# Second RMS norm, router input and split of h: transposing the unnormalised residual and applying the row scale afterwards

A Trainium2 kernel in raw Bass, reviewed for correctness before it was run.

## The reference

~~~python
import math
import jax, jax.numpy as jnp
from jax import lax
import numpy as np
D_MODEL = 1024
BATCH = 1
SEQ = 256
DEPTH = 1
CHUNK = 64
D_MIX = D_MODEL
D_GMLP = D_MIX // 2
GMLP_GROUPS = 4
GMLP_GROUP_W = D_GMLP // GMLP_GROUPS
SGU_BLOCK = 128
D_DIFF = D_MIX - D_GMLP
DIFF_HEADS = 4
DIFF_QK_DIM = D_DIFF // DIFF_HEADS // 2
DIFF_V_DIM = 2 * DIFF_QK_DIM
Q_BLOCK = 128
REL_BUCKETS = 32
REL_MAX_DIST = 128
N_EXPERTS = 32
TOP_K = 4
D_EXPERT = D_MODEL
SWIGLU_ALPHA = 1.702
SWIGLU_LIMIT = 7.0
MOE_BLOCK = 256
NORM_EPS = 1e-5
NEG_INF = -1e30
D_IN = 2 * D_GMLP + 2 * D_DIFF + DIFF_HEADS * DIFF_V_DIM
kernel_name = 'hybrid_gmlp_diffattn_moe'
F32 = jnp.float32
def rms_norm(x, g):
    xf = x.astype(F32)
    y = xf * lax.rsqrt(jnp.mean(xf * xf, axis=-1, keepdims=True) + NORM_EPS)
    return (y * g.astype(F32)).astype(x.dtype)
def layer_norm(x, g, b):
    xf = x.astype(F32)
    mu = jnp.mean(xf, axis=-1, keepdims=True)
    xc = xf - mu
    y = xc * lax.rsqrt(jnp.mean(xc * xc, axis=-1, keepdims=True) + NORM_EPS)
    return (y * g.astype(F32) + b.astype(F32)).astype(x.dtype)
def rel_bucket(rel):
    nb = REL_BUCKETS // 2
    max_exact = nb // 2
    side = jnp.where(rel > 0, nb, 0)
    n = jnp.abs(rel)
    nf = jnp.maximum(n, 1).astype(F32)
    large = max_exact + (jnp.log(nf / max_exact) / math.log(REL_MAX_DIST / max_exact)
                         * (nb - max_exact)).astype(jnp.int32)
    large = jnp.minimum(large, nb - 1)
    return side + jnp.where(n < max_exact, n, large)
def gmlp_sgu(z, ln_g, ln_b, w_s, b_s):
    B, S = z.shape[0], z.shape[1]
    u, v = jnp.split(z, 2, axis=-1)
    v = layer_norm(v, ln_g, ln_b)
    n_blk = S // SGU_BLOCK
    v = v.reshape(B, n_blk, SGU_BLOCK, GMLP_GROUPS, GMLP_GROUP_W)
    pos = jnp.arange(SGU_BLOCK)
    mask = (pos[None, :] // CHUNK) <= (pos[:, None] // CHUNK)
    w = jnp.where(mask[None], w_s, 0)
    sv = jnp.einsum('gij,bnjgc->bnigc', w, v) + b_s.T[None, None, :, :, None]
    return u * sv.reshape(B, S, D_GMLP)
def diff_attention(q, k, v, rel_table, lam, subln_g, lam_init):
    B, S = q.shape[0], q.shape[1]
    n_blk = S // Q_BLOCK
    scale = DIFF_QK_DIM ** -0.5
    qb = q.reshape(B, n_blk, Q_BLOCK, DIFF_HEADS, 2, DIFF_QK_DIM).transpose(1, 0, 3, 4, 2, 5)
    kt = k.transpose(0, 2, 3, 1, 4)
    vt = v.transpose(0, 2, 1, 3)
    kpos = jnp.arange(S)
    def block(args):
        qblk, bi = args
        qpos = bi * Q_BLOCK + jnp.arange(Q_BLOCK)
        rel = kpos[None, :] - qpos[:, None]
        bias = rel_table[rel_bucket(rel)].astype(F32).transpose(2, 0, 1)
        visible = (kpos[None, :] // CHUNK) <= (qpos[:, None] // CHUNK)
        logits = jnp.einsum('bhmqd,bhmkd->bhmqk', qblk, kt).astype(F32) * scale + bias[None, :, None]
        logits = jnp.where(visible, logits, NEG_INF)
        p = jax.nn.softmax(logits, axis=-1)
        attn = p[:, :, 0] - lam * p[:, :, 1]
        return jnp.einsum('bhqk,bhkd->bhqd', attn.astype(v.dtype), vt)
    o = lax.map(block, (qb, jnp.arange(n_blk)))
    o = o.transpose(1, 0, 3, 2, 4).reshape(B, S, DIFF_HEADS, DIFF_V_DIM)
    o = rms_norm(o, subln_g) * (1.0 - lam_init)
    return o.reshape(B, S, D_DIFF)
def moe(h, router_w, router_b, w1, b1, w2, b2):
    B, S, D = h.shape
    n = B * S
    hf = h.reshape(n, D)
    logits = (hf @ router_w + router_b).astype(F32)
    top_v, top_e = lax.top_k(logits, TOP_K)
    gate = jax.nn.softmax(top_v, axis=-1).astype(h.dtype)
    nk = n * TOP_K
    e_flat = top_e.reshape(nk).astype(jnp.int32)
    tok_flat = jnp.arange(nk, dtype=jnp.int32) // TOP_K
    g_flat = gate.reshape(nk)
    order = jnp.argsort(e_flat)
    e_sorted = e_flat[order]
    counts = jax.ops.segment_sum(jnp.ones((nk,), jnp.int32), e_flat, num_segments=N_EXPERTS)
    starts = jnp.cumsum(counts) - counts
    padded = (counts + MOE_BLOCK - 1) // MOE_BLOCK * MOE_BLOCK
    pad_end = jnp.cumsum(padded)
    pad_start = pad_end - padded
    dest = pad_start[e_sorted] + jnp.arange(nk, dtype=jnp.int32) - starts[e_sorted]
    n_blocks = -(-nk // MOE_BLOCK) + N_EXPERTS
    cap = n_blocks * MOE_BLOCK
    row_tok = jnp.zeros((cap,), jnp.int32).at[dest].set(tok_flat[order])
    row_gate = jnp.zeros((cap,), h.dtype).at[dest].set(g_flat[order])
    block_start = jnp.arange(n_blocks, dtype=jnp.int32) * MOE_BLOCK
    block_exp = jnp.minimum(jnp.sum(pad_end[None, :] <= block_start[:, None], axis=1),
                            N_EXPERTS - 1).astype(jnp.int32)
    def expert_block(args):
        tok, gt, e = args
        a = hf[tok] @ w1[e] + b1[e]
        a_glu = jnp.minimum(a[:, ::2], SWIGLU_LIMIT)
        a_lin = jnp.clip(a[:, 1::2], -SWIGLU_LIMIT, SWIGLU_LIMIT)
        act = a_glu * jax.nn.sigmoid(SWIGLU_ALPHA * a_glu) * (a_lin + 1)
        return (act @ w2[e] + b2[e]) * gt[:, None]
    out = lax.map(expert_block, (row_tok.reshape(n_blocks, MOE_BLOCK),
                                 row_gate.reshape(n_blocks, MOE_BLOCK), block_exp))
    y = jnp.zeros((n, D), h.dtype).at[row_tok].add(out.reshape(cap, D))
    return y.reshape(B, S, D)
def setup_inputs(seed: int = 0) -> dict:
    key = jax.random.key(seed)
    ks = jax.random.split(key, 24)
    nrm = lambda k, shape: jax.random.normal(k, shape, F32)
    L = DEPTH
    return {
        'x': nrm(ks[0], (BATCH, SEQ, D_MODEL)),
        'rel_bias_table': 0.5 * nrm(ks[1], (REL_BUCKETS, DIFF_HEADS)),
        'mix_norm_g': 1.0 + 0.02 * nrm(ks[2], (L, D_MODEL)),
        'w_in': nrm(ks[3], (L, D_MODEL, D_IN)) * D_MODEL ** -0.5,
        'sgu_ln_g': 1.0 + 0.02 * nrm(ks[4], (L, D_GMLP)),
        'sgu_ln_b': 0.02 * nrm(ks[5], (L, D_GMLP)),
        'sgu_w': nrm(ks[6], (L, GMLP_GROUPS, SGU_BLOCK, SGU_BLOCK)) * SGU_BLOCK ** -0.5,
        'sgu_b': 1.0 + 0.1 * nrm(ks[7], (L, GMLP_GROUPS, SGU_BLOCK)),
        'gmlp_out_g': 1.0 + 0.02 * nrm(ks[8], (L, D_GMLP)),
        'lambda_q1': 0.1 * nrm(ks[9], (L, DIFF_QK_DIM)),
        'lambda_k1': 0.1 * nrm(ks[10], (L, DIFF_QK_DIM)),
        'lambda_q2': 0.1 * nrm(ks[11], (L, DIFF_QK_DIM)),
        'lambda_k2': 0.1 * nrm(ks[12], (L, DIFF_QK_DIM)),
        'diff_subln_g': 1.0 + 0.02 * nrm(ks[13], (L, DIFF_V_DIM)),
        'w_out': nrm(ks[14], (L, D_MIX, D_MODEL)) * D_MIX ** -0.5,
        'ffn_norm_g': 1.0 + 0.02 * nrm(ks[15], (L, D_MODEL)),
        'router_w': nrm(ks[16], (L, D_MODEL, N_EXPERTS)) * D_MODEL ** -0.5,
        'router_b': 0.01 * nrm(ks[17], (L, N_EXPERTS)),
        'w_mlp1': nrm(ks[18], (L, N_EXPERTS, D_MODEL, 2 * D_EXPERT)) * D_MODEL ** -0.5,
        'b_mlp1': 0.01 * nrm(ks[19], (L, N_EXPERTS, 2 * D_EXPERT)),
        'w_mlp2': nrm(ks[20], (L, N_EXPERTS, D_EXPERT, D_MODEL)) * D_EXPERT ** -0.5,
        'b_mlp2': 0.01 * nrm(ks[21], (L, N_EXPERTS, D_MODEL)),
        'final_norm_g': 1.0 + 0.02 * nrm(ks[22], (D_MODEL,)),
    }
def reference(x, rel_bias_table, mix_norm_g, w_in, sgu_ln_g, sgu_ln_b, sgu_w, sgu_b, gmlp_out_g,
              lambda_q1, lambda_k1, lambda_q2, lambda_k2, diff_subln_g, w_out, ffn_norm_g,
              router_w, router_b, w_mlp1, b_mlp1, w_mlp2, b_mlp2, final_norm_g):
    B, S = x.shape[0], x.shape[1]
    for l in range(DEPTH):
        h = rms_norm(x, mix_norm_g[l])
        proj = h @ w_in[l]
        z, q, k, v = jnp.split(proj, [2 * D_GMLP, 2 * D_GMLP + D_DIFF, 2 * D_GMLP + 2 * D_DIFF], axis=-1)
        g_out = gmlp_sgu(jax.nn.gelu(z, approximate=False), sgu_ln_g[l], sgu_ln_b[l], sgu_w[l], sgu_b[l])
        g_out = rms_norm(g_out, gmlp_out_g[l])
        lam_init = 0.8 - 0.6 * math.exp(-0.3 * l)
        lam = (jnp.exp(jnp.sum(lambda_q1[l].astype(F32) * lambda_k1[l].astype(F32)))
               - jnp.exp(jnp.sum(lambda_q2[l].astype(F32) * lambda_k2[l].astype(F32))) + lam_init)
        d_out = diff_attention(q.reshape(B, S, DIFF_HEADS, 2, DIFF_QK_DIM),
                               k.reshape(B, S, DIFF_HEADS, 2, DIFF_QK_DIM),
                               v.reshape(B, S, DIFF_HEADS, DIFF_V_DIM),
                               rel_bias_table, lam, diff_subln_g[l], lam_init)
        x = x + jnp.concatenate([g_out, d_out], axis=-1) @ w_out[l]
        x = x + moe(rms_norm(x, ffn_norm_g[l]), router_w[l], router_b[l],
                    w_mlp1[l], b_mlp1[l], w_mlp2[l], b_mlp2[l])
    return rms_norm(x, final_norm_g)
_drawn_inputs = setup_inputs
def setup_inputs(seed=0):
    import zlib
    import numpy as np
    out = dict(_drawn_inputs(seed))
    spreads = {}
    factors = {'sgu_ln_g': 9.859,
     'sgu_ln_b': 24.857,
     'lambda_q1': 3.291,
     'lambda_k1': 7.332,
     'diff_subln_g': 12.237,
     'router_b': 10.609,
     'b_mlp1': 29.171,
     'b_mlp2': 21.78,
     'final_norm_g': 22.656,
     'gmlp_out_g': 10.293,
     'lambda_k2': 8.654,
     'sgu_b': 3.602,
     'ffn_norm_g': 3.864}
    for name, (base, spread) in spreads.items():
        noise = np.random.default_rng([zlib.crc32(name.encode()), seed]).standard_normal(out[name].shape)
        drawn = base * np.exp(spread * noise) if base else spread * noise
        out[name] = __import__('jax').numpy.asarray(drawn.astype(out[name].dtype))
    for name, factor in factors.items():
        out[name] = (out[name] * factor).astype(out[name].dtype)
    return out
~~~

## The kernel before

This version passed the check below.

Parts that the change does not touch are left out, as marked.

~~~python
import math
import numpy as np
import concourse.bass as bass
from concourse import mybir
from contextlib import ExitStack
TOKENS, D = 256, 1024
P = 128
TT = TOKENS // P
KC = D // P
GM = 512
GROUPS = 4
HEADS, QK = 4, 64
BUCKETS, MAX_DIST = 32, 128
EXPERTS, TOP_K = 32, 4
SLOTS = 64
MAX_EXTRA = (TOKENS * TOP_K - 1) // SLOTS
EPS = 1e-5
LIMIT, ALPHA = 7.0, 1.702
LAM_INIT = 0.8 - 0.6 * math.exp(0.0)
MASKED = -1e30
REL = 384
def bucket_onehot():
# ... lines 23 to 31 left out
def hybrid_block_kernel(nc, a, out):
    f32, bf16, i32, u32 = mybir.dt.float32, mybir.dt.bfloat16, mybir.dt.int32, mybir.dt.uint32
    ALU = mybir.AluOpType
    ACT = mybir.ActivationFunctionType
    AX = mybir.AxisListType.X
    ds = bass.ds
    rel_scratch = nc.dram_tensor("rel_scratch", (HEADS, REL), f32, kind="Internal").ap()
# ... lines 39 to 46 left out
    with ctx:
        def sb(name, shape, dt=f32):
            return ctx.enter_context(nc.sbuf_tensor(name, shape, dt))
        def sem(name):
            return ctx.enter_context(nc.semaphore(name))
# ... lines 52 to 54 left out
        N_WIN = 3
        WIN = KC * 512
        win_space = sb("win_space", [P, N_WIN * WIN])
        OUTSIDE = (0, 2, 4)
# ... lines 59 to 71 left out
        LW = P + TOKENS
# ... lines 73 to 87 left out
        H_PARTS = 3 * D // 2
# ... lines 89 to 94 left out
        IW = 256
# ... lines 96 to 112 left out
        EARLY = len(second_w1)
# ... lines 114 to 121 left out
        VR = 25
# ... lines 123 to 155 left out
        S_X, S_MAX, S_NEG, S_SUM, S_BN, S_MV, S_LN = cols(2), cols(16), cols(16), cols(16), cols(12), cols(4), cols(2)
# ... lines 157 to 159 left out
        ps = ctx.enter_context(nc.psum_tensor("ps", [P, 8, 512], f32))
        up_ps = ps[:, 0:2, :]
        gather_ps = ps[:, 2, :].rearrange("p (k s) -> p k s", k=KC)
        y_ps = ps[:, 3, :]
        def moe_ps(t, half):
            return ps[:, 4 + 2 * t + half, :]
        x_in = [sem(f"x_in{t}") for t in range(TT)]
# ... lines 167 to 171 left out
        UNITS = U1 + U2
# ... lines 173 to 175 left out
        dve_step, act_step, pool_step = sem("dve_step"), sem("act_step"), sem("pool_step")
        eps_ready, consts, b1_split = sem("eps_ready"), sem("consts"), sem("b1_split")
        square_sum, root = sem("square_sum"), sem("root")
        x_normed, x_turned, feat_ready = sem("x_normed"), sem("x_turned"), sem("feat_ready")
        vec_turned, vec_ready = sem("vec_turned"), sem("vec_ready")
        rel_made, rel_row_ready, rel_flipped, rel_ready = sem("rel_made"), sem("rel_row_ready"), sem("rel_flipped"), sem("rel_ready")
        sgu_turned, sgu_ready = sem("sgu_turned"), sem("sgu_ready")
        lam_sums, lam_exps, lam_one, lam_spread, lam_ready = sem("lam_sums"), sem("lam_exps"), sem("lam_one"), sem("lam_spread"), sem("lam_ready")
        kq_done, kq_ready, v_done, v_ready = sem("kq_done"), sem("kq_ready"), sem("v_done"), sem("v_ready")
        logits_done, biased, exps_done, attn_ready = sem("logits_done"), sem("biased"), sem("exps_done"), sem("attn_ready")
        zv_done, zu_done, z_active = sem("zv_done"), sem("zu_done"), sem("z_active")
        attn_turned, attn_t_ready, heads_done = sem("attn_turned"), sem("attn_t_ready"), sem("heads_done")
        ln_done, spatial_done, sgu_out = sem("ln_done"), sem("spatial_done"), sem("sgu_out")
        mix_normed, mix_turned = sem("mix_normed"), sem("mix_turned")
        h_split, h_rest = sem("h_split"), sem("h_rest")
        h_low, half_square, half_mean = sem("h_low"), sem("half_square"), sem("half_mean")
        mixed_done, x2_ready, h2_ready = sem("mixed_done"), sem("x2_ready"), sem("h2_ready")
        h2_turned, h2_feat = sem("h2_turned"), sem("h2_feat")
        router_done, top_ready, top_exps, chosen_ready = sem("router_done"), sem("top_ready"), sem("top_exps"), sem("chosen_ready")
        gates_ready = sem("gates_ready")
        ranks_done, counts_done, gates_turned, gates_t_ready = sem("ranks_done"), sem("counts_done"), sem("gates_turned"), sem("gates_t_ready")
        jobs_ready = sem("jobs_ready")
        units_used = sem("units_used")
        route_step, hot_ready, gated_ready, pick_ready = sem("route_step"), sem("hot_ready"), sem("gated_ready"), sem("pick_ready")
        gather_done, gathered_ready = sem("gather_done"), sem("gathered_ready")
        glu_ready, lin_ready, sig_ready, prod_ready, act_ready = sem("glu_ready"), sem("lin_ready"), sem("sig_ready"), sem("prod_ready"), sem("act_ready")
        scatter_turned, scatter_ready = sem("scatter_turned"), sem("scatter_ready")
        act_turned, act_t_ready, y_ready = sem("act_turned"), sem("act_t_ready"), sem("y_ready")
        moe_done, x3_ready, y_out = sem("moe_done"), sem("x3_ready"), sem("y_out")
        y_out_late = sem("y_out_late")
        last_squares, last_mean, last_root = sem("last_squares"), sem("last_mean"), sem("last_root")
        last_scale, x3_scaled = sem("last_scale"), sem("x3_scaled")
        block = ctx.enter_context(nc.Block())
# ... lines 209 to 227 left out
        W_IN_ORDER = [3, 2, 4, 1, 0]
        @block.sync
        def _(sp):
# ... lines 231 to 235 left out
            for s in range(3):
                c = W_IN_ORDER[s]
                sp.dma_start(win_slot(s), w_in_d[:, :, c * 512:(c + 1) * 512]).then_inc(win_in[s], 16)
                if s == 0:
# ... lines 240 to 244 left out
                    sp.dma_start(router_w[:, :, :], router_w_d).then_inc(router_in, 16)
                    sp.dma_start(router_b[:, :], bass.AP(a["router_b"].tensor, 0, [[0, P], [1, EXPERTS]])).then_inc(router_in, 16)
            sp.wait_ge(rel_stored, 16)
            for u in range(U1 - 2):
# ... lines 249 to 257 left out
            sp.wait_ge(zv_done, TT)
            sp.dma_start(win_slot(0), w_out_d[:, :, 512:1024]).then_inc(win_in[0], 16)
            sp.wait_ge(heads_done, 1)
            for v in (2, 3):
                load_first_w2(sp, 0, v)
            sp.wait_ge(b1_split, 1)
            sp.wait_ge(sgu_turned, 1)
            for u in range(U1, UNITS):
                load_unit(sp, 1, u).then_inc(unit_in[u], 16)
            sp.wait_ge(zu_done, TT)
            for v in (0, 1):
                load_first_w2(sp, 0, v)
            sp.wait_ge(mixed_done, 3)
            for u in (0, 1):
                load_second_w1(sp, u)
            sp.wait_ge(h_low, TT)
            load_second_w1(sp, 2)
            for u in range(EARLY):
                sp.wait_ge(units_used, u + 1)
                load_unit(sp, 2, u).then_inc(unit_in[u], 16)
            for u in range(EARLY, U1):
                sp.wait_ge(units_used, u + 1)
                load_unit(sp, 1, u).then_inc(unit_in[u], 16)
            for v in range(U2):
                sp.wait_ge(units_used, U1 + v + 1)
                load_first_w2(sp, 2, v)
            sp.wait_ge(units_used, UNITS + EARLY)
            sp.dma_start(b2_sb, a["b_mlp2"][0]).then_inc(late_in, 16)
            sp.dma_start(final_g, bass.AP(a["final_norm_g"].tensor, 0, [[0, P], [1, D]])).then_inc(late_in, 16)
            for u in range(EARLY, U1):
                sp.wait_ge(units_used, UNITS + u + 1)
# ... lines 289 to 318 left out
        def _(pool):
# ... lines 320 to 324 left out
            def settle():
                pool.wait_ge(pool_step, made[0])
            pool.dma_start(vec_rows[16:20, :], a["gmlp_out_g"].rearrange("l (k p) -> (l k) p", p=P)).then_inc(vec_more_in, 16)
            pool.dma_start(vec_rows[20:21, :], a["diff_subln_g"]).then_inc(vec_more_in, 16)
            pool.dma_start(rel_table, a["rel_bias_table"]).then_inc(rel_in, 16)
            step(g.memset(ident[:, :], 0.0))
            step(g.memset(flip[:, :], 0.0))
            settle()
            g.affine_select(out=ident[:, :], in_=ident[:, :], compare_op=ALU.not_equal, fill=1.0,
                            base=0, pattern=[[-1, P]], channel_multiplier=1).then_inc(consts, 1)
            pool.dma_start(onehot_sb, a["bucket_onehot"]).then_inc(rel_in, 16)
            g.affine_select(out=flip[:, :], in_=flip[:, :], compare_op=ALU.not_equal, fill=1.0,
                            base=1 - P, pattern=[[1, P]], channel_multiplier=1).then_inc(consts, 1)
# ... lines 338 to 349 left out
            for part in range(3):
                settle()
                step(g.affine_select(out=pick[:, :], in_=pick[:, :], compare_op=ALU.not_equal, fill=1.0,
                                     base=-part * EXPERTS, pattern=[[-1, EXPERTS]], channel_multiplier=1))
            pool.wait_ge(b1_in, 48)
            step(g.tensor_copy(b1_parts[:, :], b1_raw))
            settle()
            step(g.tensor_tensor(b1_rest[EXPERTS:2 * EXPERTS, :], b1_raw[EXPERTS:2 * EXPERTS, :],
                                 b1_parts[EXPERTS:2 * EXPERTS, :], ALU.subtract))
            step(g.tensor_tensor(b1_rest[2 * EXPERTS:, :], b1_raw[2 * EXPERTS:, :],
                                 b1_parts[2 * EXPERTS:, :], ALU.subtract))
            settle()
            step(g.tensor_copy(b1_parts[EXPERTS:2 * EXPERTS, :], b1_rest[EXPERTS:2 * EXPERTS, :]))
            step(g.tensor_copy(b1_parts[2 * EXPERTS:, :], b1_rest[2 * EXPERTS:, :]))
            settle()
            step(g.tensor_tensor(b1_raw[2 * EXPERTS:, :], b1_rest[2 * EXPERTS:, :],
                                 b1_parts[2 * EXPERTS:, :], ALU.subtract))
            settle()
            g.tensor_copy(b1_parts[2 * EXPERTS:, :], b1_raw[2 * EXPERTS:, :]).then_inc(b1_split, 1)
            pool.wait_ge(b1_split, 1)
            for t in range(TT):
                pool.wait_ge(h2_turned, 2 * t + 2)
                pool.wait_ge(h_split, 2 * t + 1)
                g.tensor_tensor(h[:, t, :], h[:, t, :], h_parts[t][:, 0, :], ALU.subtract).then_inc(h_rest, 1)
                pool.wait_ge(h_split, 2 * t + 2)
                g.tensor_tensor(h_parts[t][:, 2, :], h[:, t, :], h_parts[t][:, 1, :], ALU.subtract).then_inc(h_low, 1)
            pool.wait_ge(late_in, 32)
            for t in range(TT):
                pool.wait_ge(x3_ready, 2 * t + 2)
                g.tensor_tensor(x_scaled[:, t, :], x[:, t, 512:D], final_g[:, 512:D], ALU.mult).then_inc(x3_scaled, 1)
        @block.scalar
        def _(act):
            s = nc.scalar
            made = [0]
            def link(ins):
                made[0] += 1
                ins.then_inc(act_step, 1)
                act.wait_ge(act_step, made[0])
            act.dma_start(vec_rows[0:8, :], a["mix_norm_g"].rearrange("l (k p) -> (l k) p", p=P)).then_inc(vec_in, 16)
            act.dma_start(vec_rows[8:16, :], a["ffn_norm_g"].rearrange("l (k p) -> (l k) p", p=P)).then_inc(vec_in, 16)
            act.dma_start(vec_rows[21:25, :], a["sgu_b"][0]).then_inc(vec_in, 16)
            act.wait_ge(eps_ready, 1)
            link(s.activation(st(S_X), eps[:, :], ACT.Sqrt))
            for t in range(TT):
                act.wait_ge(x_in[t], 16)
                link(s.activation(junk[:, :], x[:, t, :], ACT.Square, accum_out=st(S_X + t)))
                s.activation(st(S_X + t), st(S_X + t), ACT.Sqrt, bias=eps[:, :], scale=1.0 / D).then_inc(root, 1)
            act.wait_ge(rel_made, 1)
            s.activation(rel_row, ps[0:HEADS, 5, 0:REL], ACT.Copy).then_inc(rel_row_ready, 1)
            act.wait_ge(rel_row_ready, 1)
            act.dma_start(rel_scratch, rel_row).then_inc(rel_stored, 16)
# ... lines 401 to 407 left out
            for n in range(4):
                act.wait_ge(kq_done, n + 1)
                dst = (k_t if n < 2 else q_t)[:, 2 * (n % 2):2 * (n % 2) + 2, :]
                s.activation(dst.rearrange("p h k -> p (h k)"), ps[:, n, :], ACT.Copy,
                             scale=1.0 if n < 2 else QK ** -0.5).then_inc(kq_ready, 1)
            for t in range(TT):
                act.wait_ge(v_done, t + 1)
                s.activation(v_sb[:, t, :], ps[:, 4 + t, :], ACT.Copy).then_inc(v_ready, 1)
            def exps(hd):
                for t in range(TT):
# ... lines 418 to 440 left out
            act.wait_ge(act_step, made[0])
            s.activation(st(S_HEAD, 8), st(S_HEAD, 8), ACT.Sqrt, bias=eps[:, :], scale=1.0 / P).then_inc(root, 1)
            for t in range(TT):
                act.wait_ge(zu_done, t + 1)
                s.activation(gate_u[:, t, :], ps[:, t, :], ACT.Gelu).then_inc(z_active, 1)
            for t in range(TT):
                act.wait_ge(sgu_out, t + 1)
                link(s.activation(junk[:, 0:GM], gate_u[:, t, :], ACT.Square, accum_out=st(S_GATE + t)))
            s.activation(st(S_GATE, 2), st(S_GATE, 2), ACT.Sqrt, bias=eps[:, :], scale=1.0 / GM).then_inc(root, 1)
            def half_squares(t, half):
                act.wait_ge(x2_ready, 2 * t + half + 1)
                return s.activation(junk[:, half * 512:(half + 1) * 512], x[:, t, half * 512:(half + 1) * 512], ACT.Square,
                                    accum_out=st(S_X2 + 2 * t + half)).then_inc(half_square, 1)
            def second_root(t):
                act.wait_ge(half_square, 2 * t + 2)
                act.wait_ge(half_mean, t + 1)
                s.activation(st(S_X2 + 2 * t + 1), st(S_X2 + 2 * t + 1), ACT.Sqrt, bias=st(S_X2 + 2 * t),
                             scale=1.0 / D).then_inc(root, 1)
            def high(t):
                act.wait_ge(mix_turned, 4)
                if t == 1:
                    act.wait_ge(mixed_done, 4)
                act.wait_ge(h2_ready, 2 * t + 2)
                s.activation(h_parts[t][:, 0, :], h[:, t, :], ACT.Copy).then_inc(h_split, 1)
            def middle(t):
                act.wait_ge(h_rest, t + 1)
                s.activation(h_parts[t][:, 1, :], h[:, t, :], ACT.Copy).then_inc(h_split, 1)
            half_squares(0, 0)
            half_squares(0, 1)
            second_root(0)
            high(0)
            half_squares(1, 0)
            half_squares(1, 1)
            second_root(1)
            middle(0)
            high(1)
            middle(1)
            for t in range(TT):
                act.wait_ge(top_ready, t + 1)
                s.activation(gates[:, t, :], top_v[:, t, 0:TOP_K], ACT.Exp, bias=st(S_TOP + t),
                             accum_out=st(S_GSUM + t)).then_inc(top_exps, 1)
            def expert_pass(n):
                act.wait_ge(glu_ready, n + 1)
                s.activation(sig, glu, ACT.Sigmoid, scale=ALPHA).then_inc(sig_ready, 1)
                act.wait_ge(scatter_turned, n + 1)
                s.activation(scatter.rearrange("p t s -> p (t s)"), up_ps[:, 1, 0:TT * P], ACT.Copy).then_inc(scatter_ready, 1)
                act.wait_ge(act_turned, n + 1)
                s.activation(act_t.rearrange("p c s -> p (c s)"), up_ps[:, 0, :], ACT.Copy).then_inc(act_t_ready, 1)
                act.wait_ge(units_used, n * UNITS + UNITS)
                s.activation(y_sb, y_ps, ACT.Copy).then_inc(y_ready, 1)
            with act.Fori(0, EXPERTS) as e:
                expert_pass(e)
# ... lines 493 to 498 left out
            for t in range(TT):
                for half in range(2):
                    act.wait_ge(x3_ready, 2 * t + half + 1)
                    c = slice(half * 512, (half + 1) * 512)
                    s.activation(junk[:, c], x[:, t, c], ACT.Square, accum_out=st(S_X3 + 2 * t + half)).then_inc(last_squares, 1)
                act.wait_ge(last_squares, 2 * t + 2)
                act.wait_ge(last_mean, t + 1)
                r = st(S_X3 + 2 * t + 1)
                s.activation(r, r, ACT.Sqrt, bias=st(S_X3 + 2 * t), scale=1.0 / D).then_inc(last_root, 1)
            for t in range(TT):
                act.wait_ge(last_scale, t + 1)
                act.wait_ge(x3_scaled, t + 1)
                s.activation(x_scaled[:, t, :], x_scaled[:, t, :], ACT.Copy, scale=st(S_X3 + 2 * t + 1)).then_inc(y_out_late, 1)
                act.wait_ge(y_out_late, t + 1)
                act.dma_start(out_d[:, t, 512:D], x_scaled[:, t, :]).then_inc(stored, 16)
        @block.vector
        def _(dve):
            v = nc.vector
            made = [0]
            def link(ins):
                made[0] += 1
                ins.then_inc(dve_step, 1)
                dve.wait_ge(dve_step, made[0])
            def turned_out(bank, k0, t, scale):
                return v.tensor_tensor(feat_t[:, k0:k0 + 4, t * P:(t + 1) * P],
                                       ps[:, bank, :].rearrange("p (k s) -> p k s", k=4),
# ... lines 525 to 527 left out
            for t in range(TT):
                dve.wait_ge(root, t + 1)
                link(v.reciprocal(st(S_X + t), st(S_X + t)))
                v.tensor_scalar(h[:, t, :], x[:, t, :], st(S_X + t), None, ALU.mult).then_inc(x_normed, 1)
            dve.wait_ge(vec_turned, 1)
            link(v.tensor_copy(vec_cols[:, :], ps[:, 4, 0:VR]))
            v.tensor_scalar(subln_g, subln_g, 1.0 - LAM_INIT, None, ALU.mult).then_inc(vec_ready, 1)
            dve.wait_ge(vec_ready, 1)
            for n in range(4):
                dve.wait_ge(x_turned, n + 1)
                turned_out(n, 4 * (n % 2), n // 2, mix_g[:, 4 * (n % 2):4 * (n % 2) + 4]).then_inc(feat_ready, 1)
            dve.wait_ge(lam_in, 64)
            for n in range(2):
# ... lines 541 to 548 left out
            link(v.tensor_tensor(lam_work[:, QK + 4:QK + 5], lam_work[:, QK + 3:QK + 4], lam_work[:, QK + 2:QK + 3], ALU.subtract))
            v.tensor_scalar(lam_work[:, QK + 5:QK + 6], lam_work[:, QK + 4:QK + 5], -LAM_INIT, None, ALU.add).then_inc(lam_one, 1)
            for n in range(2):
                dve.wait_ge(rel_flipped, n + 1)
# ... lines 553 to 558 left out
            def bias_head(hd):
                for t in range(TT):
                    for m in range(2):
# ... lines 562 to 566 left out
                        link(v.tensor_tensor_reduce(
                            out=probs[:, hd, m, lo:hi], in0=ps[:, bank, lo:hi],
                            in1=rel_bias[:, hd, (P if t == 0 else 0):TOKENS], scale=1.0, scalar=-3e38,
                            op0=ALU.add, op1=ALU.max, accum_out=st(S_MAX + n)))
                        v.tensor_scalar(st(S_NEG + n), st(S_MAX + n), -1.0, None, ALU.mult).then_inc(biased, 1)
            def mix_head(hd):
                dve.wait_ge(exps_done, 4 * hd + 4)
                r = st(S_SUM + 4 * hd, 4)
                link(v.reciprocal(r, r))
                for t in range(TT):
# ... lines 577 to 581 left out
                    v.scalar_tensor_tensor(out=p1, in0=p2, scalar=st(c + 1), in1=p1,
                                           op0=ALU.mult, op1=ALU.add).then_inc(attn_ready, 1)
            def turn_head(hd):
                dve.wait_ge(attn_turned, hd + 1)
# ... lines 586 to 600 left out
            for t in range(TT):
                gv = gate_v[:, t, :]
                link(v.tensor_scalar(gv, gv, st(S_MV + 2 * t), st(S_LN + t), ALU.subtract, ALU.mult))
                link(v.tensor_tensor(gv, gv, ln_g, ALU.mult))
                v.tensor_tensor(gv, gv, ln_b, ALU.add).then_inc(ln_done, 1)
            dve.wait_ge(root, 4)
            link(v.reciprocal(st(S_HEAD, 8), st(S_HEAD, 8)))
            for t in range(TT):
                v.tensor_tensor(heads_out[:, t, :].rearrange("p (h d) -> p h d", h=HEADS),
                                ps[:, 4 + t, :].rearrange("p (h d) -> p h d", h=HEADS),
                                st(S_HEAD + 4 * t, 4).unsqueeze(2).broadcast_to([P, HEADS, P]),
                                ALU.mult).then_inc(mix_normed, 1)
            for t in range(TT):
                dve.wait_ge(mix_turned, t + 1)
                turned_out(6 + t, 4, t, subln_g.broadcast_to([P, 4])).then_inc(feat_ready, 1)
            for t in range(TT):
                dve.wait_ge(z_active, 3 + t)
                dve.wait_ge(spatial_done, t + 1)
                for gr in range(GROUPS):
                    c = slice(gr * P, (gr + 1) * P)
                    ins = v.scalar_tensor_tensor(out=gate_u[:, t, c], in0=ps[:, 2 + t, c], scalar=sgu_b[:, gr:gr + 1],
                                                 in1=gate_u[:, t, c], op0=ALU.add, op1=ALU.mult)
                ins.then_inc(sgu_out, 1)
            dve.wait_ge(root, 5)
            link(v.reciprocal(st(S_GATE, 2), st(S_GATE, 2)))
            for t in range(TT):
                v.tensor_scalar(gate_u[:, t, :], gate_u[:, t, :], st(S_GATE + t), None, ALU.mult).then_inc(mix_normed, 1)
            for t in range(TT):
                dve.wait_ge(mix_turned, 3 + t)
                turned_out(t, 0, t, gmlp_g).then_inc(feat_ready, 1)
            def residual(n):
                dve.wait_ge(mixed_done, n + 1)
                t, half = n // 2, n % 2
                c = slice(half * 512, (half + 1) * 512)
                v.tensor_tensor(x[:, t, c], ps[:, 4 + n, :], x[:, t, c], ALU.add).then_inc(x2_ready, 1)
            def half_root(t):
                dve.wait_ge(half_square, 2 * t + 1)
                c = st(S_X2 + 2 * t)
                v.tensor_scalar(c, c, 1.0 / D, EPS, ALU.mult, ALU.add).then_inc(half_mean, 1)
            def second_norm(t):
                dve.wait_ge(root, 6 + t)
                r = st(S_X2 + 2 * t + 1)
                link(v.reciprocal(r, r))
                for half in range(2):
                    c = slice(half * 512, (half + 1) * 512)
                    v.tensor_scalar(h[:, t, c], x[:, t, c], r, None, ALU.mult).then_inc(h2_ready, 1)
            def features(n):
                dve.wait_ge(h2_turned, n + 1)
                turned_out(n, 4 * (n % 2), n // 2, ffn_g[:, 4 * (n % 2):4 * (n % 2) + 4]).then_inc(h2_feat, 1)
            def choose(t):
                dve.wait_ge(router_done, t + 1)
                link(v.tensor_tensor(logits[:, t, :], ps[:, 4 + t, 0:EXPERTS], router_b[:, :], ALU.add))
                link(v.max(top_v[:, t, :], logits[:, t, :]))
                link(v.max_index(top_i[:, t, :], top_v[:, t, :], logits[:, t, :]))
                link(v.tensor_copy(top_f[:, t, :], top_i[:, t, :]))
                link(v.tensor_tensor(top_hot[:, t], expert_no[:, :].unsqueeze(1).broadcast_to([P, TOP_K, EXPERTS]),
                                     top_f[:, t, 0:TOP_K].unsqueeze(2).broadcast_to([P, TOP_K, EXPERTS]), ALU.is_equal))
                v.tensor_reduce(out=chosen[:, t, :], in_=top_hot[:, t].rearrange("p k e -> p e k"), op=ALU.add,
                                axis=AX).then_inc(chosen_ready, 1)
                v.tensor_scalar(st(S_TOP + t), top_v[:, t, 0:1], -1.0, None, ALU.mult).then_inc(top_ready, 1)
            for n in range(2):
                residual(n)
            half_root(0)
            second_norm(0)
            residual(2)
            features(0)
            features(1)
            residual(3)
            half_root(1)
            dve.wait_ge(b1_split, 1)
            dve.wait_ge(router_in, 32)
            second_norm(1)
            features(2)
            features(3)
            choose(0)
            choose(1)
            v.tensor_copy(pick_now[:, :], pick[:, 0:1].broadcast_to([3 * EXPERTS, SLOTS])).then_inc(pick_ready, 1)
            dve.wait_ge(chosen_ready, 2)
            dve.wait_ge(ranks_done, 1)
            for t in range(TT):
                ins = v.scalar_tensor_tensor(out=routes[:, 0:EXPERTS, t], in0=ps[:, 6, t * EXPERTS:(t + 1) * EXPERTS],
                                             scalar=1.0, in1=chosen[:, t, :], op0=ALU.add, op1=ALU.mult)
            link(ins)
            def one_hots(route):
                for t in range(TT):
                    ins = v.tensor_scalar(hot[:, t, :], slot_no[:, 0, :], route[:, t:t + 1], None, ALU.is_equal)
                ins.then_inc(hot_ready, 1)
            def gated_hots(n, half=0):
                if not (isinstance(n, int) and n == 0):
                    dve.wait_ge(scatter_turned, n)
                for t in range(TT):
                    ins = v.tensor_scalar(hot_gated[:, t, :], slot_no[:, :, :].rearrange("p j s -> p (j s)"),
                                          route_now[:, half, t:t + 1], route_now[:, half, 2 + t:3 + t], ALU.is_equal, ALU.mult)
                ins.then_inc(gated_ready, 1)
            def gathered_out(n):
                dve.wait_ge(gather_done, n + 1)
                v.tensor_tensor(gathered_t, gather_ps, ffn_g.unsqueeze(2).broadcast_to([P, KC, SLOTS]), ALU.mult).then_inc(gathered_ready, 1)
            def swiglu(n, between=None):
                dve.wait_ge(units_used, n * UNITS + U1)
# ... lines 700 to 703 left out
                dve.wait_ge(sig_ready, n + 1)
                v.tensor_tensor(sig, sig, glu, ALU.mult).then_inc(prod_ready, 1)
                dve.wait_ge(prod_ready, n + 1)
                v.scalar_tensor_tensor(out=act_in, in0=lin, scalar=1.0, in1=sig, op0=ALU.add, op1=ALU.mult).then_inc(act_ready, 1)
            one_hots(routes[:, 0, :])
            dve.wait_ge(top_exps, 2)
# ... lines 710 to 712 left out
            gathered_out(0)
            v.tensor_reduce(out=gated, in_=top_gated.rearrange("p t k e -> p t e k"), op=ALU.add, axis=AX).then_inc(gates_ready, 1)
            dve.wait_ge(gates_ready, 1)
            link(v.tensor_copy(routes[:, 0:EXPERTS, 2:4].rearrange("p e t -> p t e"), gated))
# ... lines 717 to 753 left out
            with dve.If(more > 0):
                with dve.Fori(0, MAX_EXTRA) as j:
# ... lines 756 to 759 left out
                    dve.wait_ge(route_step, j * 2 + EXPERTS + 1)
                    v.tensor_scalar(route_now[:, 1, 0:TT], route_now[:, 1, 0:TT], job_f[:, 3, ds(j, 1)], None, ALU.subtract).then_inc(route_step, 1)
                    dve.wait_ge(route_step, j * 2 + EXPERTS + 2)
                    one_hots(route_now[:, 1, :])
# ... lines 764 to 767 left out
            for t in range(TT):
                for half in range(2):
                    dve.wait_ge(moe_done, 2 * t + half + 1)
                    c = slice(half * 512, (half + 1) * 512)
                    v.tensor_tensor(x[:, t, c], moe_ps(t, half), x[:, t, c], ALU.add).then_inc(x3_ready, 1)
                dve.wait_ge(last_squares, 2 * t + 1)
                m = st(S_X3 + 2 * t)
                v.tensor_scalar(m, m, 1.0 / D, EPS, ALU.mult, ALU.add).then_inc(last_mean, 1)
            dve.wait_ge(late_in, 32)
            for t in range(TT):
                dve.wait_ge(last_root, t + 1)
                r = st(S_X3 + 2 * t + 1)
                v.reciprocal(r, r).then_inc(last_scale, 1)
                dve.wait_ge(last_scale, t + 1)
                v.scalar_tensor_tensor(out=x[:, t, 0:512], in0=x[:, t, 0:512], scalar=r, in1=final_g[:, 0:512],
                                       op0=ALU.mult, op1=ALU.mult).then_inc(y_out, 1)
        @block.tensor
        def _(pe):
            mm = nc.tensor.matmul
            def turn(dst, src, n=P):
                return nc.tensor.transpose(dst, src, ident[0:n, 0:n])
            def keep_warm(bank, count):
                w = ones[:, :].bitcast(bf16)
                for _ in range(count):
# ... lines 792 to 795 left out
            for n in range(4):
# ... lines 797 to 802 left out
                if n == 1:
                    pe.wait_ge(vec_in, 48)
                    pe.wait_ge(vec_more_in, 32)
                    turn(ps[:, 4, 0:VR], vec_rows[:, :], VR).then_inc(vec_turned, 1)
            keep_warm(6, 18)
            pe.wait_ge(feat_ready, 4)
# ... lines 809 to 876 left out
            for t in range(TT):
# ... lines 878 to 881 left out
                if t == 0:
                    for t2 in range(TT):
                        pe.wait_ge(ln_done, 3 + t2)
                        for gr in range(GROUPS):
                            c = slice(gr * P, (gr + 1) * P)
                            last = mm(ps[:, 2 + t2, c], sgu_t[:, gr, :], gate_v[:, t2, c], start=True, stop=True)
                        last.then_inc(spatial_done, 1)
            for t in range(TT):
                pe.wait_ge(mix_normed, t + 1)
                for c in range(4):
                    last = turn(ps[:, 6 + t, c * P:(c + 1) * P], heads_out[:, t, c * P:(c + 1) * P])
                last.then_inc(mix_turned, 1)
            def mixed(n, ks):
                t, half = n // 2, n % 2
                for k in ks:
                    last = mm(ps[:, 4 + n, :], feat_t[:, k, t * P:(t + 1) * P],
                              win_slot((2, 0)[half])[:, k, :], start=(k == 4), stop=(k == 3))
                return last
            pe.wait_ge(win_in[2], 32)
            pe.wait_ge(win_in[0], 48)
            for n in range(4):
                pe.wait_ge(feat_ready, 5 + n // 2)
                mixed(n, range(4, KC))
            for t in range(TT):
                pe.wait_ge(mix_normed, 3 + t)
                for c in range(4):
                    last = turn(ps[:, t, c * P:(c + 1) * P], gate_u[:, t, c * P:(c + 1) * P])
                last.then_inc(mix_turned, 1)
            def second_turn(n):
                pe.wait_ge(h2_ready, n + 1)
                for c in range(4):
                    k = 4 * (n % 2) + c
                    last = turn(ps[:, n, c * P:(c + 1) * P], h[:, n // 2, k * P:(k + 1) * P])
                last.then_inc(h2_turned, 1)
            def router(t):
                pe.wait_ge(x2_ready, t + 1)
                for k in range(KC):
                    if k % 4 == 0:
                        pe.wait_ge(h2_feat, 2 * t + k // 4 + 1)
                    last = mm(ps[:, 4 + t, 0:EXPERTS], feat_t[:, k, t * P:(t + 1) * P],
                              router_w[:, k, :], start=(k == 0), stop=(k == KC - 1))
                last.then_inc(router_done, 1)
            for n in range(4):
                pe.wait_ge(feat_ready, 7 + n // 2)
                if n == 3:
                    second_turn(0)
                    second_turn(1)
                mixed(n, range(4)).then_inc(mixed_done, 1)
            pe.wait_ge(router_in, 32)
            router(0)
            keep_warm(0, 8)
            second_turn(2)
            second_turn(3)
            router(1)
            keep_warm(3, 8)
            pe.wait_ge(consts, 2)
            pe.wait_ge(b1_split, 1)
            pe.wait_ge(x2_ready, 4)
            pe.wait_ge(chosen_ready, 1)
            mm(ps[:, 7, 0:EXPERTS], ones[:, :], chosen[:, 0, :], start=True, stop=False)
            mm(ps[:, 6, 0:EXPERTS], before[:, :], chosen[:, 0, :], start=True, stop=True)
            mm(ps[:, 6, EXPERTS:2 * EXPERTS], ones[:, :], chosen[:, 0, :], start=True, stop=False)
            pe.wait_ge(chosen_ready, 2)
            mm(ps[:, 6, EXPERTS:2 * EXPERTS], before[:, :], chosen[:, 1, :], start=False, stop=True).then_inc(ranks_done, 1)
            mm(ps[:, 7, 0:EXPERTS], ones[:, :], chosen[:, 1, :], start=False, stop=True).then_inc(counts_done, 1)
            def gates_product():
                pe.wait_ge(gates_t_ready, 1)
                pe.wait_ge(late_in, 32)
                for t in range(TT):
                    for half in range(2):
                        mm(moe_ps(t, half), gated_t[:, t * P:(t + 1) * P], b2_sb[:, half * 512:(half + 1) * 512],
                           start=False, stop=False, skip_group_check=True)
            def gather(n):
# ... lines 955 to 1023 left out
            def main_pass(e, first=False, last=False):
# ... lines 1025 to 1033 left out
                elif not first and not last:
                    combine(e - 1)
                if not last:
                    gather(e + 1)
                turn_scatter(e)
                if last:
                    keep_warm(2, 8)
                turn_act(e)
                if last:
                    keep_warm(2, 6)
                down(e)
                if last:
                    keep_warm(2, 6)
            up_bias(0)
            keep_warm(3, 8)
            pe.wait_ge(h_split, 2 * TT)
            pe.wait_ge(h_low, TT)
            gather(0)
            main_pass(0, first=True)
            pe.wait_ge(gates_ready, 1)
            for t in range(TT):
                last = turn(ps[0:EXPERTS, 5, t * P:(t + 1) * P], gated[:, t, :])
            last.then_inc(gates_turned, 1)
            main_pass(1)
            gates_product()
            for e in range(2, 5):
                main_pass(e)
            with pe.Fori(5, EXPERTS - 1) as e:
                main_pass(e)
            main_pass(EXPERTS - 1, last=True)
            pe.wait_ge(jobs_ready, 1)
            more = pe.value_load(n_extra[0:1, 0:1], min_val=0, max_val=MAX_EXTRA)
# ... lines 1066 to 1077 left out
_INS = ["x", "rel_bias_table", "mix_norm_g", "w_in", "sgu_ln_g", "sgu_ln_b", "sgu_w", "sgu_b", "gmlp_out_g",
        "lambda_q1", "lambda_k1", "lambda_q2", "lambda_k2", "diff_subln_g", "w_out", "ffn_norm_g",
        "router_w", "router_b", "w_mlp1", "b_mlp1", "w_mlp2", "b_mlp2", "final_norm_g"]
def kernel(**inputs):
# ... lines 1082 to 1086 left out
    ins = {name: nc.dram_tensor(f"in_{name}", v.shape, mybir.dt.from_np(v.dtype), kind="ExternalInput").ap()
           for name, v in arrays.items()}
    out = nc.dram_tensor("y", (1, TOKENS, D), mybir.dt.float32, kind="ExternalOutput").ap()
# ... lines 1090 to 1093 left out
~~~

## The change

The change takes the second RMS norm off the router's critical path. TensorE now transposes the residual `x` as soon as each half is ready. VectorE multiplies in the norm gain while evacuating PSUM, and `choose` applies the per-row scale to the router logits. ScalarE forms the high bf16 part straight from `x` with the row scale, and the high/middle/low split runs in half-rows so that ScalarE and GpSimd overlap. VectorE's feature evacuations are interleaved with the remaining residual adds to fill its idle time.

~~~diff
--- before.py
+++ after.py
@@ -187,11 +187,11 @@
         attn_turned, attn_t_ready, heads_done = sem("attn_turned"), sem("attn_t_ready"), sem("heads_done")
         ln_done, spatial_done, sgu_out = sem("ln_done"), sem("spatial_done"), sem("sgu_out")
         mix_normed, mix_turned = sem("mix_normed"), sem("mix_turned")
         h_split, h_rest = sem("h_split"), sem("h_rest")
-        h_low, half_square, half_mean = sem("h_low"), sem("half_square"), sem("half_mean")
+        h_low, half_square, half_mean, scale_ready = sem("h_low"), sem("half_square"), sem("half_mean"), sem("scale_ready")
         mixed_done, x2_ready, h2_ready = sem("mixed_done"), sem("x2_ready"), sem("h2_ready")
-        h2_turned, h2_feat = sem("h2_turned"), sem("h2_feat")
+        x2_turned, x2_feat = sem("x2_turned"), sem("x2_feat")
         router_done, top_ready, top_exps, chosen_ready = sem("router_done"), sem("top_ready"), sem("top_exps"), sem("chosen_ready")
         gates_ready = sem("gates_ready")
         ranks_done, counts_done, gates_turned, gates_t_ready = sem("ranks_done"), sem("counts_done"), sem("gates_turned"), sem("gates_t_ready")
         jobs_ready = sem("jobs_ready")
@@ -269,9 +269,9 @@
                 load_first_w2(sp, 0, v)
             sp.wait_ge(mixed_done, 3)
             for u in (0, 1):
                 load_second_w1(sp, u)
-            sp.wait_ge(h_low, TT)
+            sp.wait_ge(h_low, 2 * TT)
             load_second_w1(sp, 2)
             for u in range(EARLY):
                 sp.wait_ge(units_used, u + 1)
                 load_unit(sp, 2, u).then_inc(unit_in[u], 16)
@@ -367,13 +367,17 @@
             settle()
             g.tensor_copy(b1_parts[2 * EXPERTS:, :], b1_raw[2 * EXPERTS:, :]).then_inc(b1_split, 1)
             pool.wait_ge(b1_split, 1)
             for t in range(TT):
-                pool.wait_ge(h2_turned, 2 * t + 2)
-                pool.wait_ge(h_split, 2 * t + 1)
-                g.tensor_tensor(h[:, t, :], h[:, t, :], h_parts[t][:, 0, :], ALU.subtract).then_inc(h_rest, 1)
-                pool.wait_ge(h_split, 2 * t + 2)
-                g.tensor_tensor(h_parts[t][:, 2, :], h[:, t, :], h_parts[t][:, 1, :], ALU.subtract).then_inc(h_low, 1)
+                for half in range(2):
+                    c = slice(half * 512, (half + 1) * 512)
+                    pool.wait_ge(h2_ready, 2 * t + half + 1)
+                    pool.wait_ge(h_split, 4 * t + half + 1)
+                    g.tensor_tensor(h[:, t, c], h[:, t, c], h_parts[t][:, 0, c], ALU.subtract).then_inc(h_rest, 1)
+                for half in range(2):
+                    c = slice(half * 512, (half + 1) * 512)
+                    pool.wait_ge(h_split, 4 * t + 2 + half + 1)
+                    g.tensor_tensor(h_parts[t][:, 2, c], h[:, t, c], h_parts[t][:, 1, c], ALU.subtract).then_inc(h_low, 1)
             pool.wait_ge(late_in, 32)
             for t in range(TT):
                 pool.wait_ge(x3_ready, 2 * t + 2)
                 g.tensor_tensor(x_scaled[:, t, :], x[:, t, 512:D], final_g[:, 512:D], ALU.mult).then_inc(x3_scaled, 1)
@@ -459,21 +463,25 @@
             def high(t):
                 act.wait_ge(mix_turned, 4)
                 if t == 1:
                     act.wait_ge(mixed_done, 4)
-                act.wait_ge(h2_ready, 2 * t + 2)
-                s.activation(h_parts[t][:, 0, :], h[:, t, :], ACT.Copy).then_inc(h_split, 1)
+                act.wait_ge(scale_ready, t + 1)
+                for half in range(2):
+                    c = slice(half * 512, (half + 1) * 512)
+                    s.activation(h_parts[t][:, 0, c], x[:, t, c], ACT.Copy, scale=st(S_X2 + 2 * t + 1)).then_inc(h_split, 1)
             def middle(t):
-                act.wait_ge(h_rest, t + 1)
-                s.activation(h_parts[t][:, 1, :], h[:, t, :], ACT.Copy).then_inc(h_split, 1)
+                for half in range(2):
+                    c = slice(half * 512, (half + 1) * 512)
+                    act.wait_ge(h_rest, 2 * t + half + 1)
+                    s.activation(h_parts[t][:, 1, c], h[:, t, c], ACT.Copy).then_inc(h_split, 1)
             half_squares(0, 0)
             half_squares(0, 1)
             second_root(0)
             high(0)
             half_squares(1, 0)
+            middle(0)
             half_squares(1, 1)
             second_root(1)
-            middle(0)
             high(1)
             middle(1)
             for t in range(TT):
                 act.wait_ge(top_ready, t + 1)
@@ -639,18 +647,20 @@
                 v.tensor_scalar(c, c, 1.0 / D, EPS, ALU.mult, ALU.add).then_inc(half_mean, 1)
             def second_norm(t):
                 dve.wait_ge(root, 6 + t)
                 r = st(S_X2 + 2 * t + 1)
-                link(v.reciprocal(r, r))
+                v.reciprocal(r, r).then_inc(scale_ready, 1)
+                dve.wait_ge(scale_ready, t + 1)
                 for half in range(2):
                     c = slice(half * 512, (half + 1) * 512)
                     v.tensor_scalar(h[:, t, c], x[:, t, c], r, None, ALU.mult).then_inc(h2_ready, 1)
             def features(n):
-                dve.wait_ge(h2_turned, n + 1)
-                turned_out(n, 4 * (n % 2), n // 2, ffn_g[:, 4 * (n % 2):4 * (n % 2) + 4]).then_inc(h2_feat, 1)
+                dve.wait_ge(x2_turned, n + 1)
+                turned_out(n, 4 * (n % 2), n // 2, ffn_g[:, 4 * (n % 2):4 * (n % 2) + 4]).then_inc(x2_feat, 1)
             def choose(t):
                 dve.wait_ge(router_done, t + 1)
-                link(v.tensor_tensor(logits[:, t, :], ps[:, 4 + t, 0:EXPERTS], router_b[:, :], ALU.add))
+                link(v.scalar_tensor_tensor(out=logits[:, t, :], in0=ps[:, 4 + t, 0:EXPERTS], scalar=st(S_X2 + 2 * t + 1),
+                                            in1=router_b[:, :], op0=ALU.mult, op1=ALU.add))
                 link(v.max(top_v[:, t, :], logits[:, t, :]))
                 link(v.max_index(top_i[:, t, :], top_v[:, t, :], logits[:, t, :]))
                 link(v.tensor_copy(top_f[:, t, :], top_i[:, t, :]))
                 link(v.tensor_tensor(top_hot[:, t], expert_no[:, :].unsqueeze(1).broadcast_to([P, TOP_K, EXPERTS]),
@@ -661,18 +671,18 @@
             for n in range(2):
                 residual(n)
             half_root(0)
             second_norm(0)
-            residual(2)
             features(0)
             features(1)
+            residual(2)
+            features(2)
             residual(3)
             half_root(1)
+            features(3)
             dve.wait_ge(b1_split, 1)
             dve.wait_ge(router_in, 32)
             second_norm(1)
-            features(2)
-            features(3)
             choose(0)
             choose(1)
             v.tensor_copy(pick_now[:, :], pick[:, 0:1].broadcast_to([3 * EXPERTS, SLOTS])).then_inc(pick_ready, 1)
             dve.wait_ge(chosen_ready, 2)
@@ -907,31 +917,30 @@
                 for c in range(4):
                     last = turn(ps[:, t, c * P:(c + 1) * P], gate_u[:, t, c * P:(c + 1) * P])
                 last.then_inc(mix_turned, 1)
             def second_turn(n):
-                pe.wait_ge(h2_ready, n + 1)
+                pe.wait_ge(x2_ready, n + 1)
                 for c in range(4):
                     k = 4 * (n % 2) + c
-                    last = turn(ps[:, n, c * P:(c + 1) * P], h[:, n // 2, k * P:(k + 1) * P])
-                last.then_inc(h2_turned, 1)
+                    last = turn(ps[:, n, c * P:(c + 1) * P], x[:, n // 2, k * P:(k + 1) * P])
+                last.then_inc(x2_turned, 1)
             def router(t):
                 pe.wait_ge(x2_ready, t + 1)
                 for k in range(KC):
                     if k % 4 == 0:
-                        pe.wait_ge(h2_feat, 2 * t + k // 4 + 1)
+                        pe.wait_ge(x2_feat, 2 * t + k // 4 + 1)
                     last = mm(ps[:, 4 + t, 0:EXPERTS], feat_t[:, k, t * P:(t + 1) * P],
                               router_w[:, k, :], start=(k == 0), stop=(k == KC - 1))
                 last.then_inc(router_done, 1)
             for n in range(4):
                 pe.wait_ge(feat_ready, 7 + n // 2)
                 if n == 3:
                     second_turn(0)
                     second_turn(1)
+                    second_turn(2)
                 mixed(n, range(4)).then_inc(mixed_done, 1)
             pe.wait_ge(router_in, 32)
             router(0)
-            keep_warm(0, 8)
-            second_turn(2)
             second_turn(3)
             router(1)
             keep_warm(3, 8)
             pe.wait_ge(consts, 2)
@@ -1045,10 +1054,10 @@
                 if last:
                     keep_warm(2, 6)
             up_bias(0)
             keep_warm(3, 8)
-            pe.wait_ge(h_split, 2 * TT)
-            pe.wait_ge(h_low, TT)
+            pe.wait_ge(h_split, 4 * TT)
+            pe.wait_ge(h_low, 2 * TT)
             gather(0)
             main_pass(0, first=True)
             pe.wait_ge(gates_ready, 1)
             for t in range(TT):
~~~

## The check

The check is the build for the chip, then a run in the instruction-level simulator with its race detector on. The run must end, and the outputs must be finite and agree with the reference within bounds. The ways it can end:

A. it passes
B. a data race: two accesses to the same memory (SBUF, PSUM or DRAM) that nothing orders, a PSUM bank conflict among them
C. a semaphore race: a wait that different increments can meet, or an increment or clear that is not ordered with a wait and can change what the wait sees
D. deadlock or hang: instructions wait on each other for ever, whether the build finds the cycle, the simulator stops, or the run times out
E. NaN or inf turns up in an output or on the way
F. wrong values: finite, but they differ from the reference by more than the check allows
G. a read of memory that was never written or still holds another tile's data, or an access out of bounds
H. the build refuses the kernel: no space, an operand or instruction that the hardware rules do not allow, or a check of the builder such as low-precision accumulation
I. the chip stops the program with an error

## The review, before the run

**Least trusted: `feat_t` around the fourth mixing product.**

TensorE at `n == 3` now runs `second_turn(0)`, `second_turn(1)`, `second_turn(2)`, and only then `mixed(3, range(4)).then_inc(mixed_done, 1)`. With n = 3, `t, half = n // 2, n % 2` gives t = 1. The stationary operand is therefore `feat_t[:, k, 128:256]` for k = 0..3, the gMLP features of the second token tile.

VectorE now runs `features(1)`, `residual(2)`, `features(2)`, `residual(3)`. `features(2)` calls `turned_out(2, 0, 1, ...)`, whose output is `feat_t[:, k0:k0 + 4, t * P:(t + 1) * P]`, that is `feat_t[:, 0:4, 128:256]`. These are the same bytes.

What orders the two:
- `features(2)` waits only for `x2_turned` >= 3. `second_turn(2)` raises that before `mixed(3)` is issued.
- VectorE's latest `mixed_done` wait is 3, in `residual(2)`. The wait for 4 is in `residual(3)`, after the write.
- `mixed(3)` waits for `feat_ready` >= 8, which is the older write and says nothing about the new one.

The old order was safe because `features(2)` followed `residual(3)`, whose `mixed_done` >= 4 covered the read. Now the write becomes ready just as TensorE starts the four matmuls. It is a live write-after-read conflict, and values could be spoiled too. `features(0)` and `features(1)` write only columns 0:128, last read by `mixed(1)`, so they are safe. `features(3)` writes k = 4..7 after `residual(3)`, so it is safe.

**Deadlock.** `second_turn(2)` needs `x2_ready` 3, from `residual(2)`, which needs `mixed_done` 3; `mixed(2)` precedes it on TensorE. VectorE reaches `residual(2)` through `root` 6, `x2_turned` 1 and 2, all supplied earlier. `features(3)` needs `second_turn(3)`, behind `router(0)`, which needs `x2_feat` 1 and 2, already raised. ScalarE's `middle(0)` needs GpSimd after `b1_split`, and the visible GpSimd code before that waits only on loads and its own steps. No cycle.

**Counts.** `h_split` goes high(0) 1–2, middle(0) 3–4, high(1) 5–6, middle(1) 7–8. GpSimd's waits `4 * t + half + 1` and `4 * t + 2 + half + 1` match, as does TensorE's `4 * TT`. `h_rest` reaches 4, and `2 * t + half + 1` matches. `h_low` reaches 4 and both waiters use `2 * TT`. `scale_ready` has one increment per t.

**`h` and `h_parts`.** VectorE writes `h` and raises `h2_ready`; GpSimd waits for it before its in-place subtract. TensorE no longer reads `h`, so dropping GpSimd's transpose wait is fine. `h_parts[1]` keeps ScalarE's `mixed_done` >= 4 guard, carried to GpSimd by `h_split`.

**PSUM.** Bank 2 is rewritten by `second_turn(2)` after `feat_ready` 8, which follows the SGU readers. Bank 3 is evacuated before `router(1)` passes `x2_feat` 4, hence before `keep_warm(3, 8)`. Router banks 4 and 5 follow their residual readers.

**Scale column.** The reciprocal in `S_X2 + 2t + 1` is published by `scale_ready`. VectorE waits for it before using it in `second_norm` and, later in its own order, in `choose`; ScalarE waits in `high`.

**Numerics.** A row scale commutes with the transpose and the product, and the bias is added after scaling, so the logits agree up to fp32 rounding. The high part is the same product rounded to bf16, and the remainder is taken against `h`.

**Build.** `choose` has a single PSUM tensor input, and the new slices are plain 512-column halves.

Chances: A 4%, B 90%, C 1%, D 1%, E 0.5%, F 2%, G 0.5%, H 0.5%, I 0.5%.

Forecast: B

## The result

The version failed with a data race.

~~~text
RaceCondition: Single-core race (core 0)
WRITE(feat_t) without proper synchronization with prior op READ(feat_t) which is PE instruction #300, but this WRITE is only synchronized with PE instructions through #299.
Prior Instruction I-1585 :  PE Matmult out=[dt.float32@ps_set+3584:[[4096, 128], [1, 512]]] in=[dt.float32@win_space_set:[[12288, 128], [1, 512]], dt.float32@feat_t_set+128:[[2048, 128], [1, 128]]] start_tensor_calc=False stop_tensor_calc=False tile_size=(128, 128) tile_position=(0, 0) 
Current Instruction I-948 : DVE TensorTensor wait:S[x2_turned]>=3 out=[dt.float32@feat_t_set+128:[[2048, 128], [256, 4], [1, 128]]] in=[dt.float32@ps_set+1024:[[4096, 128], [1, 512]], dt.float32@vec_cols_set+8:[[25, 128], [1, 4], [0, 128]]] op=AluOpType.mult  update:S[x2_feat]++1
~~~

## The repair

A later version passed the same check. Against the failing version:

~~~diff
--- before.py
+++ after.py
@@ -669,21 +669,21 @@
                                 axis=AX).then_inc(chosen_ready, 1)
                 v.tensor_scalar(st(S_TOP + t), top_v[:, t, 0:1], -1.0, None, ALU.mult).then_inc(top_ready, 1)
             for n in range(2):
                 residual(n)
             half_root(0)
             second_norm(0)
             features(0)
             features(1)
             residual(2)
-            features(2)
             residual(3)
             half_root(1)
+            features(2)
             features(3)
             dve.wait_ge(b1_split, 1)
             dve.wait_ge(router_in, 32)
             second_norm(1)
             choose(0)
             choose(1)
             v.tensor_copy(pick_now[:, :], pick[:, 0:1].broadcast_to([3 * EXPERTS, SLOTS])).then_inc(pick_ready, 1)
             dve.wait_ge(chosen_ready, 2)
             dve.wait_ge(ranks_done, 1)
~~~

## Why

**The two accesses.** The tool's operands identify both instructions.

- The write is "DVE TensorTensor wait:S[x2_turned]>=3", with input `ps_set+1024`. Banks are 512 words wide, so this is bank 2. Its output is `feat_t_set+128` with pattern `[256, 4], [1, 128]`, which is `feat_t[:, 0:4, 128:256]`. Only `features(2)` calls `turned_out(2, 0, 1, ...)` behind that wait value.
- The read is a matmul into `ps_set+3584`. Since 3584 / 512 = 7, that is `ps[:, 4 + n, :]` with n = 3. Its stationary operand is `feat_t_set+128` with 128 columns, and neither start nor stop is set. In `mixed(3, range(4))` that is k = 0: start belongs to k = 4 and stop to k = 3.

So `features(2)` can overwrite gMLP features of the second token tile before `mixed(3)` has read them.

**Why nothing orders them.** At `n == 3` TensorE issues `second_turn(0)`, `second_turn(1)`, `second_turn(2)` and then `mixed(n, range(4)).then_inc(mixed_done, 1)`. The last transpose of `second_turn(2)` takes `x2_turned` to 3, which releases `features(2)`. At that point VectorE knows TensorE only up to that transpose.

The next TensorE instruction is the k = 0 matmul. By code order this fits the message: the read is "PE instruction #300" and the write is "only synchronized with PE instructions through #299". VectorE's latest `mixed_done` wait is the 3 in `residual(2)`. The wait for 4 sits in `residual(3)`, which the new VectorE order places after `features(2)`.

**What the change removed.** The version before had two edges for this reuse. `second_turn(2)` stood after `mixed(3)` in TensorE's stream, so `h2_turned` >= 3 already implied that the read was over. Also, `features(2)` followed `residual(3)`, whose `mixed_done` >= 4 covers the read directly. The change moved the transpose ahead of `mixed(3)` and the evacuation ahead of `residual(3)`, so both edges went at once. Either one would have been enough.

**The repair.** It moves `features(2)` below `residual(3)` and `half_root(1)`. The line that cures the fault is the wait inside `residual(3)`, `dve.wait_ge(mixed_done, n + 1)` with n = 3. The last matmul of `mixed(3)` raises `mixed_done` to 4, so the write follows all four reads. This is a real ordering edge and does not merely silence the check.

Standing after `half_root(1)` as well is not needed for the ordering. Placing `features(2)` directly after `residual(3)` would give the same edge (not run). The early `second_turn(2)` stays: it reads `x` and writes bank 2, and bank 2 simply waits longer to be evacuated. The half-row split, `scale_ready`, the scaling in `choose` and the new semaphore counts are untouched by the repair and have no part in this fault.

An alternative that keeps VectorE's order is to move `second_turn(2)` after `mixed(3)` (not run).

**Not settled.** The run stopped at the race. It does not show whether the failing version's values would have been wrong, or how much time the reordering saved.

## On a chip

Harm is possible on a chip: the fourth mixing product could take the unnormalised residual times the norm gain in place of gMLP features for some or all of k = 0..3, spoiling half of the second token tile's residual without any error. The Trainium skill's "Trainium Architecture — The Big Picture" states that engines run in parallel and that unsynchronised access to the same memory is a real hazard, and the code holds no semaphore between the two. Nothing shown tells how often the write would arrive before the later weight loads.

## The review in hindsight

The review was right, in both letter and place. The deciding step was to turn `features(2)` and `mixed(3, range(4))` into byte ranges, `feat_t[:, 0:4, 128:256]` in both cases, and then ask which wait VectorE had passed: "VectorE's latest `mixed_done` wait is 3, in `residual(2)`." The tool names exactly that pair.

One statement was incomplete: "The old order was safe because `features(2)` followed `residual(3)`". The old TensorE stream also had `second_turn(2)` after `mixed(3)`, so the wait on `h2_turned` gave the same guarantee by itself. Seeing both edges shows that the fault needed the moves on both engines together, and that, by the code, undoing either one orders this pair (only the VectorE move was undone in a run).

The other checks (semaphore counts, deadlock, PSUM banks, the scale column) are not contradicted: the later version, which moves only `features(2)`, passes.

## What to carry to other kernels

When an instruction that signals is moved earlier in its engine's stream, list everything that used to stand before it: a wait on that signal no longer covers the instructions the signal has jumped over. Here the wait for `x2_turned` >= 3 still proved that the transpose was done, but no longer that the matmuls of `mixed(3)` were. For a buffer used in two phases, such as `feat_t`, write out the byte range of each late reader and each early writer, and name the wait that puts the last read before the first new write.
